# A change to a kernel

A Trainium2 kernel in Tile. Each change is traced through the code before it is run; then its result is given, and at the end why.

## The inputs

From the reference program:

~~~python
D_MODEL = 2048
BATCH = 1
SEQ = 512
DEPTH = 1
MIX_WIDTH = D_MODEL
ATTN_WIDTH = MIX_WIDTH // 2
SSM_WIDTH = MIX_WIDTH - ATTN_WIDTH
ATTN_HEAD_DIM = 128
ATTN_HEADS = ATTN_WIDTH // ATTN_HEAD_DIM
MOBA_BLOCK = 256
MOBA_TOPK = 3
Q_CHUNK = 32
SSM_HEAD_DIM = 64
SSM_HEADS = SSM_WIDTH // SSM_HEAD_DIM
SSM_GROUPS = 2
SSM_HEADS_PER_GROUP = SSM_HEADS // SSM_GROUPS
SSM_STATE = 128
SSM_CONV = 4
SSD_CHUNK = 128
XBC_WIDTH = SSM_WIDTH + 2 * SSM_GROUPS * SSM_STATE
IN_COLS = 3 * ATTN_WIDTH + SSM_WIDTH + XBC_WIDTH + SSM_HEADS
SPLIT_POINTS = (ATTN_WIDTH, 2 * ATTN_WIDTH, 3 * ATTN_WIDTH,
                3 * ATTN_WIDTH + SSM_WIDTH, 3 * ATTN_WIDTH + SSM_WIDTH + XBC_WIDTH)
D_FF = 5632
FFN_CONV = 3
EPS = 1e-6
kernel_name = "hymba_moba_ssd_convglu"
_drawn_inputs = setup_inputs
def setup_inputs(seed: int = 0) -> dict:
    key = jax.random.key(seed)
    ks = jax.random.split(key, 17)
    def nrm(k, shape, scale):
        return jax.random.normal(k, shape, jnp.float32) * scale
    x = nrm(ks[0], (BATCH, SEQ, D_MODEL), 1.0)
    norm1_w = 1.0 + nrm(ks[1], (DEPTH, D_MODEL), 0.02)
    w_in = nrm(ks[2], (DEPTH, D_MODEL, IN_COLS), D_MODEL ** -0.5)
    q_norm_w = 1.0 + nrm(ks[3], (DEPTH, ATTN_HEAD_DIM), 0.02)
    k_norm_w = 1.0 + nrm(ks[4], (DEPTH, ATTN_HEAD_DIM), 0.02)
    ssm_conv_w = nrm(ks[5], (DEPTH, SSM_CONV, XBC_WIDTH), SSM_CONV ** -0.5)
    ssm_conv_b = nrm(ks[6], (DEPTH, XBC_WIDTH), 0.02)
    dt0 = jnp.exp(jax.random.uniform(ks[7], (DEPTH, SSM_HEADS), jnp.float32,
                                     minval=math.log(1e-3), maxval=math.log(1e-1)))
    dt_bias = dt0 + jnp.log(-jnp.expm1(-dt0))
    a_log = jnp.log(jax.random.uniform(ks[8], (DEPTH, SSM_HEADS), jnp.float32, minval=1.0, maxval=16.0))
    d_skip = 1.0 + nrm(ks[9], (DEPTH, SSM_HEADS), 0.1)
    ssm_norm_w = 1.0 + nrm(ks[10], (DEPTH, SSM_WIDTH), 0.02)
    w_out = nrm(ks[11], (DEPTH, MIX_WIDTH, D_MODEL), MIX_WIDTH ** -0.5)
    norm2_w = 1.0 + nrm(ks[12], (DEPTH, D_MODEL), 0.02)
    w_up = nrm(ks[13], (DEPTH, D_MODEL, 2 * D_FF), D_MODEL ** -0.5)
    ffn_conv_w = nrm(ks[14], (DEPTH, FFN_CONV, 2 * D_FF), FFN_CONV ** -0.5)
    ffn_conv_b = nrm(ks[15], (DEPTH, 2 * D_FF), 0.02)
    w_down = nrm(ks[16], (DEPTH, D_FF, D_MODEL), D_FF ** -0.5)
    return {"x": x, "norm1_w": norm1_w, "w_in": w_in, "q_norm_w": q_norm_w, "k_norm_w": k_norm_w,
            "ssm_conv_w": ssm_conv_w, "ssm_conv_b": ssm_conv_b, "dt_bias": dt_bias, "a_log": a_log,
            "d_skip": d_skip, "ssm_norm_w": ssm_norm_w, "w_out": w_out, "norm2_w": norm2_w,
            "w_up": w_up, "ffn_conv_w": ffn_conv_w, "ffn_conv_b": ffn_conv_b, "w_down": w_down}
def setup_inputs(seed=0):
    import zlib
    import numpy as np
    out = dict(_drawn_inputs(seed))
    spreads = {}
    factors = {'norm1_w': 2.95,
     'q_norm_w': 8.0,
     'k_norm_w': 8.0,
     'ssm_conv_b': 3.015,
     'ssm_norm_w': 4.67,
     'norm2_w': 4.558,
     'ffn_conv_b': 4.542,
     'd_skip': 24.324}
    for name, (base, spread) in spreads.items():
        noise = np.random.default_rng([zlib.crc32(name.encode()), seed]).standard_normal(out[name].shape)
        drawn = base * np.exp(spread * noise) if base else spread * noise
        out[name] = __import__('jax').numpy.asarray(drawn.astype(out[name].dtype))
    for name, factor in factors.items():
        out[name] = (out[name] * factor).astype(out[name].dtype)
    return out
~~~

## The kernel

This version passes the check below.

~~~python
import math
from contextlib import ExitStack
import concourse.bass as bass
import concourse.tile as tile
from concourse import mybir
from concourse._compat import with_exitstack
import concourse._compat as _compat
def _warn_once_fixed(msg, *args, **kwargs):
    kwargs.pop("level", None)
    pass
_compat.warn_once_per_call_stack = _warn_once_fixed
_compat.log.warn_once_per_call_stack = _warn_once_fixed
try:
    import concourse.bass as _b
    _b.log.warn_once_per_call_stack = _warn_once_fixed
except Exception:
    pass
F32 = mybir.dt.float32
F32R = mybir.dt.float32r
BF = mybir.dt.bfloat16
AF = mybir.ActivationFunctionType
OP = mybir.AluOpType
AX = mybir.AxisListType
D = 2048
S = 512
NK = D // 128
DH = 128
NH = 8
FF = 5632
NQ = 4
FT = FF // 128 // NQ
EPS = 1e-6
NEG = -1e30
_PC, _n = {}, 0
for _name, _w in (("nw1", 16), ("nw2", 16), ("sw", 8), ("qw", 1), ("kw", 1), ("dtb", 16),
                  ("alog", 16), ("dskip", 16), ("scw", 48), ("scb", 12)):
    _PC[_name] = _n
    _n += _w
NPC = _n
_PC["fcw"], _PC["fcb"], NPF = 0, 264, 352
def plan():
    L = []
    def fm(c0):
        L.extend(("fm", c0, h) for h in range(2))
    XB = 4096
    L.extend(("wide", XB, k) for k in range(0, NK, 2))
    fm(XB + 1024), fm(XB + 1280)
    L.extend(("z0", h, k) for h in range(2) for k in range(0, NK, 2))
    def pair(p):
        h = 2 * p
        fm(h * DH), fm(1024 + h * DH), fm(h * DH + DH)
        L.extend(("v", p, k) for k in range(0, NK, 4))
        fm(1024 + h * DH + DH)
    pair(0), pair(1)
    for i in range(4):
        fm(XB + 512 + i * 128)
    fm(XB + 1024 + 128), fm(XB + 1280 + 128)
    L.extend(("wide", 3072 + 512, k) for k in range(0, NK, 2))
    pair(2), pair(3)
    return L
OK_ORDER = list(range(8, 16)) + list(range(8))
def layout(x, norm1_w, w_in, q_norm_w, k_norm_w, ssm_conv_w, ssm_conv_b, dt_bias, a_log,
           d_skip, ssm_norm_w, w_out, norm2_w, w_up, ffn_conv_w, ffn_conv_b, w_down):
    import numpy as np
    c = np.ascontiguousarray
    xT = c(x[0].T.reshape(NK, 128, S))
    W = w_in[0].reshape(NK, 128, -1)
    def pack(blk):
        return blk.transpose(1, 0, 2).reshape(128, -1)
    wi, wz = [], []
    for kind, a, k in plan():
        if kind == "fm":
            wi.append(pack(W[k * 8:k * 8 + 8, :, a:a + 128]))
        elif kind == "wide":
            wi.append(pack(W[k:k + 2, :, a:a + 512]))
        elif kind == "v":
            wi.append(pack(W[k:k + 4, :, 2048 + a * 256:2048 + a * 256 + 256]))
        else:
            blk = W[k:k + 2]
            if a == 0:
                blk = np.concatenate([blk[:, :, 3072:3072 + 248], blk[:, :, 5632:5648]], axis=2)
            else:
                blk = blk[:, :, 3072 + 248:3072 + 512]
            wz.append(pack(blk))
    wi, wz = c(np.stack(wi)), c(np.stack(wz))
    Wo = w_out[0].reshape(NK, 128, D)
    wo = c(np.stack([pack(Wo[OK_ORDER[k:k + 2], :, :512]) for k in range(0, NK, 2)]
                    + [pack(Wo[OK_ORDER[k:k + 8], :, j * 128:j * 128 + 128])
                       for j in range(4, NK) for k in (0, 8)]))
    Wu = w_up[0].reshape(2, 8, 128, 2, FF // 128, 128)
    wu = c(Wu.transpose(4, 3, 0, 2, 1, 5).reshape(-1, 128, 1024))
    Wd = w_down[0].reshape(NQ, FT, 128, NK, 128)
    Wd = Wd.transpose(0, 3, 2, 1, 4)
    wda = c(Wd[:, :, :, :8].reshape(NQ * NK, 128, 1024))
    wdb = c(Wd[:, :, :, 8:].reshape(NQ * NK, 128, 384))
    pp = np.zeros((128, NPC), x.dtype)
    pf = np.zeros((128, NPF), x.dtype)
    def put(name, arr, pp=pp):
        pp[:, _PC[name]:_PC[name] + arr.shape[1]] = arr
    put("nw1", norm1_w[0].reshape(16, 128).T)
    put("nw2", norm2_w[0].reshape(16, 128).T)
    put("sw", ssm_norm_w[0].reshape(8, 128).T)
    put("qw", q_norm_w[0][:, None])
    put("kw", k_norm_w[0][:, None])
    for n, a in (("dtb", dt_bias), ("alog", a_log), ("dskip", d_skip)):
        put(n, np.broadcast_to(a[0][None], (128, 16)))
    put("scw", ssm_conv_w[0].reshape(4, 12, 128).transpose(2, 1, 0).reshape(128, 48))
    put("scb", ssm_conv_b[0].reshape(12, 128).T)
    put("fcw", ffn_conv_w[0].reshape(3, 88, 128).transpose(2, 1, 0).reshape(128, 264), pf)
    put("fcb", ffn_conv_b[0].reshape(88, 128).T, pf)
    return {"xT": xT, "wi": wi, "wz": wz, "wo": wo, "wu": wu, "wda": wda, "wdb": wdb, "pp": pp, "pf": pf}
@with_exitstack
def body(ctx, tc, xT, wi, wz, wo, wu, wda, wdb, pp, pf, outT, dbg={}):
    nc = tc.nc
    V, A_, T, G = nc.vector, nc.scalar, nc.tensor, nc.gpsimd
    consts = ctx.enter_context(tc.tile_pool(name="consts", bufs=1))
    wpool = ctx.enter_context(tc.tile_pool(name="w", bufs=3))
    psum = ctx.enter_context(tc.tile_pool(name="psum", bufs=4, space=bass.MemoryType.PSUM))
    dram = ctx.enter_context(tc.tile_pool(name="scratch", bufs=1, space=bass.MemoryType.DRAM))
    work = ExitStack()
    wk = work.enter_context(tc.tile_pool(name="work", bufs=1))
    ctx.enter_context(tc.manual_schedule())
    def acc_tile():
        return psum.tile([128, 512], F32, name="acc", bufs=5)
    def sm_tile():
        return psum.tile([128, 512], F32, name="sm", bufs=3)
    RW = 1024
    pieces = []
    raw_q = []
    state = {"dma": 0, "split": 0}
    def add_chunk(src, width, cuts, uses):
        ci = len(raw_q)
        raw_q.append((src, width))
        o = 0
        for w, u in zip(cuts, uses):
            pieces.append((ci, o, w, u))
            o += w
    raws, his = {}, {}
    def issue_dma(upto):
        while state["dma"] <= min(upto, len(raw_q) - 1):
            ci = state["dma"]
            src, width = raw_q[ci]
            r = wpool.tile([128, RW], F32, name="raw")
            nc.sync.dma_start(r[:, :width], src)
            raws[ci] = r
            state["dma"] += 1
    def issue_split(upto):
        while state["split"] <= min(upto, len(pieces) - 1):
            i = state["split"]
            ci, o, w, _ = pieces[i]
            issue_dma(ci)
            h = wpool.tile([128, 528], F32R, name="hi")
            l = wpool.tile([128, 528], F32R, name="lo")
            src = raws[ci][:, o:o + w]
            A_.activation(h[:, :w], src, AF.Copy)
            V.tensor_tensor(l[:, :w], src, h[:, :w].bitcast(F32), op=OP.subtract)
            his[i] = (h, l)
            state["split"] += 1
    def dump(n, ap):
        if n in dbg:
            nc.sync.dma_start(dbg[n], ap)
    A = [consts.tile([128, S], F32R, name=f"A{k}") for k in range(NK)]
    B = [consts.tile([128, S], F32R, name=f"B{k}") for k in range(NK)]
    C = [consts.tile([128, S], F32, name=f"C{k}") for k in range(NK)]
    par = consts.tile([128, NPC], F32, name="par")
    identf = consts.tile([128, 128], F32, name="identf")
    identb = consts.tile([128, 128], BF, name="identb")
    tri = consts.tile([128, 128], F32, name="tri")
    ones = consts.tile([128, 128], F32, name="ones")
    maskb = consts.tile([128, 256], BF, name="maskb")
    rbc = consts.tile([128, S], F32, name="rbc")
    rstd = consts.tile([128, 4], F32, name="rstd")
    epsms = consts.tile([128, 4], F32, name="epsms")
    nhalf = consts.tile([128, 8], F32, name="nhalf")
    ebase = consts.tile([128, 1], F32, name="ebase")
    ea_log = consts.tile([128, 16], F32, name="ea_log")
    def pc(name, i=0, n=1):
        o = _PC[name] + i
        return (p2["par"] if name[0] == "f" else par)[:, o:o + n]
    def make_consts():
        G.memset(nhalf, -0.5)
        G.memset(ebase, math.e)
        G.memset(ones, 1.0)
        G.memset(tri, 1.0)
        G.memset(identf, 1.0)
        G.affine_select(tri, tri, pattern=[[1, 128]], base=0, channel_multiplier=-1,
                        compare_op=OP.is_ge, fill=0.0)
        G.affine_select(identf, identf, pattern=[[1, 128]], base=0, channel_multiplier=-1,
                        compare_op=OP.is_equal, fill=0.0)
        V.tensor_copy(identb, identf)
        V.tensor_tensor(maskb[:, :128], tri, identf, op=OP.subtract)
        V.tensor_scalar(maskb[:, :128], maskb[:, :128], NEG, None, op0=OP.mult)
        V.memset(maskb[:, 128:], NEG)
    def stat_mm(ssq):
        p = sm_tile()
        for t in range(4):
            T.matmul(p[:, t:t + 1], ssq[:, t * 128:(t + 1) * 128], ones[:, 0:1], start=True, stop=True)
        V.tensor_scalar(rstd, p[:, 0:4], 1.0 / D, EPS, op0=OP.mult, op1=OP.add)
    def stat_bc():
        p = sm_tile()
        for t in range(4):
            T.transpose(p[:, t * 128:(t + 1) * 128], rstd[:, t:t + 1].to_broadcast([128, 128]), identf)
        A_.activation(rbc, p, AF.Copy)
    def g_norm1(ssq):
        yield
        stat_mm(ssq)
        V.tensor_scalar(epsms, rstd, EPS, None, op0=OP.mult)
        G.tensor_tensor(rstd, rstd, nhalf[:, 0:4], op=OP.pow)
        G.tensor_tensor(ea_log, ebase.to_broadcast([128, 16]), pc("alog", 0, 16), op=OP.pow)
        yield
        stat_bc()
        st["n1"] = True
    def tmp():
        return wk.tile([128, 516], F32, name="t", bufs=5)
    u_t = wk.tile([128, 516], F32, name="u")
    st = {}
    gens = []
    def spawn(g, every=1):
        next(g)
        gens.append([g, every, -1])
    def advance():
        for e in gens:
            e[2] += 1
        slow = [e for e in gens if e[1] > 1 and e[2] >= e[1]]
        slow = max(slow, key=lambda e: e[2]) if slow else None
        for e in list(gens):
            if e is slow or (e[1] == 1 and e[2] >= 1):
                e[2] = 0
                try:
                    next(e[0])
                except StopIteration:
                    gens.remove(e)
    locks = set()
    def lock(n):
        while n in locks:
            yield
        locks.add(n)
    def ssm_group(g):
        return dict(xs=wk.tile([128, 4, 512], F32, name="xs"),
                    Bf=wk.tile([128, S], F32, name="Bf"), Bt=wk.tile([128, 4, 128], F32, name="Bt"),
                    Cf=wk.tile([128, S], F32, name="Cf"), sz=wk.tile([128, 4, 512], F32, name="sz"))
    def g_conv(acc, ci, sg, kind, fi):
        V.tensor_tensor(u_t[:, 3:515], acc, rbc, op=OP.mult)
        t = tmp()
        A_.activation(t[:, :S], u_t[:, 3:515], AF.Identity, bias=pc("scb", ci), scale=pc("scw", ci * 4 + 3))
        for j in range(3):
            V.scalar_tensor_tensor(t[:, :S], u_t[:, j:j + S], pc("scw", ci * 4 + j), t[:, :S],
                                   op0=OP.mult, op1=OP.add)
        yield
        if kind == "xs":
            s = tmp()[:, :S]
        else:
            s = sg[kind]
        A_.activation(s, t[:, :S], AF.Silu)
        yield
        yield
        if kind == "Cf":
            return
        p = sm_tile()
        for c in range(4):
            T.transpose(p[:, c * 128:(c + 1) * 128], s[:, c * 128:(c + 1) * 128], identf)
        dst = sg["xs"][:, :, fi * 128:(fi + 1) * 128] if kind == "xs" else sg["Bt"]
        A_.activation(dst, p.rearrange("p (c f) -> p c f", c=4), AF.Copy)
    dtr = wk.tile([128, 4, 16], F32, name="dtr")
    loga = wk.tile([128, 4, 16], F32, name="loga")
    def g_dt():
        yield
        f = lambda x: x.rearrange("p a b -> p (a b)")
        d = f(dtr)
        xde = wk.tile([128, 512], F32, name="xde")
        na, e, s, s2, q = (xde[:, i * 64:(i + 1) * 64] for i in range(5))
        V.scalar_tensor_tensor(na, d, -1.0, d, op0=OP.mult, op1=OP.min)
        G.tensor_tensor(e, ebase.to_broadcast([128, 64]), na, op=OP.pow)
        for _ in range(4):
            yield
        V.tensor_scalar(s, e, 2.0, None, op0=OP.add)
        V.reciprocal(s, s)
        V.tensor_tensor(s, e, s, op=OP.mult)
        V.tensor_tensor(s2, s, s, op=OP.mult)
        V.tensor_scalar(q, s2, 1.0 / 17, None, op0=OP.mult)
        for n in (15, 13, 11, 9, 7, 5, 3):
            V.scalar_tensor_tensor(q, q, 1.0 / n, s2, op0=OP.add, op1=OP.mult)
        V.scalar_tensor_tensor(q, q, 1.0, s, op0=OP.add, op1=OP.mult)
        V.tensor_scalar(d, d, 0.0, None, op0=OP.max)
        V.scalar_tensor_tensor(d, q, 2.0, d, op0=OP.mult, op1=OP.add)
        V.scalar_tensor_tensor(loga, dtr, -1.0, ea_log[:, None, :].to_broadcast([128, 4, 16]),
                               op0=OP.mult, op1=OP.mult)
        st["dt"] = True
    def g_ssm(g, sg):
        while "dt" not in st or "sz%d" % g not in st:
            yield
        hs = slice(g * 8, g * 8 + 8)
        acs = wk.tile([128, 4, 8], F32, name="acs")
        ex = wk.tile([128, 3, 4, 8], F32, name="ex")
        la = wk.tile([128, 4, 8], F32, name="la")
        V.tensor_copy(la, loga[:, :, hs])
        yield
        p = sm_tile()
        for i, m in enumerate((tri, ones)):
            T.matmul(p[:, i * 32:(i + 1) * 32], m, la.rearrange("p a b -> p (a b)"), start=True, stop=True)
        fl = lambda i: ex[:, i].rearrange("p a b -> p (a b)")
        V.tensor_copy(acs.rearrange("p a b -> p (a b)"), p[:, :32])
        V.tensor_copy(fl(2), p[:, 32:64])
        V.tensor_copy(fl(0), p[:, :32])
        V.tensor_tensor(fl(1), fl(2), fl(0), op=OP.subtract)
        A_.activation(ex, ex, AF.Exp)
        h = wk.tile([128, 512], F32, name="h")
        yield
        pr = sm_tile()
        T.transpose(pr[:32, :128], acs.rearrange("p a b -> p (a b)"), identf)
        row = wk.tile([32, 128], F32, name="row")
        V.tensor_copy(row, pr[:32, :128])
        drow = dram.tile([4, 8, 128], F32, name="drow%d" % g)
        nc.sync.dma_start(drow.rearrange("a b c -> (a b) c"), row)
        pb = sm_tile()
        for c in range(4):
            cs = slice(c * 128, (c + 1) * 128)
            T.matmul(pb[:, cs], sg["Bf"][:, cs], sg["Cf"][:, cs], start=True, stop=True)
        cbm = sg["Bf"].rearrange("p (a b) -> p a b", a=4)
        V.tensor_tensor(cbm, pb.rearrange("p (a b) -> p a b", a=4), tri[:, None, :].to_broadcast([128, 4, 128]),
                        op=OP.mult)
        bc = lambda x: x[:, :, None].to_broadcast([128, 8, 64])
        hv = lambda x: x.rearrange("p (a b) -> p a b", a=8)
        for c in range(4):
            cs = slice(c * 128, (c + 1) * 128)
            E = [wk.tile([128, 4, 128], F32, name="E", bufs=2) for _ in range(2)]
            for i in range(2):
                nc.sync.dma_start(E[i], drow[c:c + 1, 4 * i:4 * i + 4, :].to_broadcast([128, 4, 128]))
            yield
            yield
            for hh in range(8):
                V.tensor_scalar(E[hh // 4][:, hh % 4, :], E[hh // 4][:, hh % 4, :],
                                acs[:, c, hh:hh + 1], 0.0, op0=OP.subtract, op1=OP.min)
            for i in range(2):
                A_.activation(E[i], E[i], AF.Exp)
            yield
            xdt = wk.tile([128, 512], F32, name="xdt")
            xde = wk.tile([128, 512], F32, name="xde")
            V.tensor_tensor(hv(xdt), hv(sg["xs"][:, c, :]), bc(dtr[:, c, hs]), op=OP.mult)
            for i in range(2):
                V.tensor_tensor(E[i], E[i], cbm[:, c:c + 1, :].to_broadcast([128, 4, 128]), op=OP.mult)
            if c < 3:
                V.tensor_tensor(hv(xde), hv(xdt), bc(ex[:, 1, c, :]), op=OP.mult)
            yield
            yield
            pd = sm_tile()
            for hh in range(8):
                T.matmul(pd[:, hh * 64:(hh + 1) * 64], E[hh // 4][:, hh % 4, :],
                         xdt[:, hh * 64:(hh + 1) * 64], start=True, stop=True)
            y = wk.tile([128, 512], F32, name="y")
            V.tensor_tensor(hv(y), hv(sg["xs"][:, c, :]), bc(pc("dskip", g * 8, 8)), op=OP.mult)
            V.tensor_tensor(y, y, pd, op=OP.add)
            if c > 0:
                po = sm_tile()
                T.matmul(po, sg["Cf"][:, cs], h, start=True, stop=True)
                t = tmp()[:, :S]
                V.tensor_tensor(hv(t), hv(po), bc(ex[:, 0, c, :]), op=OP.mult)
                V.tensor_tensor(y, y, t, op=OP.add)
            if c < 3:
                ps = sm_tile()
                T.matmul(ps, sg["Bt"][:, c, :], xde, start=True, stop=True)
                if c == 0:
                    A_.activation(h, ps, AF.Copy)
                else:
                    V.tensor_tensor(hv(h), hv(h), bc(ex[:, 2, c, :]), op=OP.mult)
                    V.tensor_tensor(h, h, ps, op=OP.add)
            yield
            V.tensor_tensor(y, y, sg["sz"][:, c, :], op=OP.mult)
            t = tmp()[:, :S]
            ss = wk.tile([128, 1], F32, name="ss", bufs=2)
            A_.activation(t, y, AF.Square, accum_out=ss)
            V.tensor_scalar(ss, ss, 1.0 / 512, EPS, op0=OP.mult, op1=OP.add)
            G.tensor_tensor(ss, ss, nhalf[:, 0:1], op=OP.pow)
            V.tensor_scalar(y, y, ss, None, op0=OP.mult)
            yield
            yield
            pt = sm_tile()
            for f in range(4):
                T.transpose(pt[:, f * 128:(f + 1) * 128], y[:, f * 128:(f + 1) * 128], identf)
            for f in range(4):
                i = g * 4 + f
                A_.activation(C[8 + i][:, cs], pt[:, f * 128:(f + 1) * 128], AF.Copy, scale=pc("sw", i))
        st["ssm%d" % g] = True
    def g_q(acc, hd):
        qh = wk.tile([128, S], F32R, name="qh", bufs=2)
        ql = wk.tile([128, S], F32R, name="ql", bufs=2)
        A_.activation(qh, acc, AF.Copy, scale=pc("qw"))
        V.scalar_tensor_tensor(ql, acc, pc("qw"), qh.bitcast(F32), op0=OP.mult, op1=OP.subtract)
        sq = tmp()[:, :S]
        A_.activation(sq, acc, AF.Square)
        hd["q"] = (qh, ql)
        yield
        scq = wk.tile([128, 4], F32, name="scq", bufs=3)
        p = sm_tile()
        for t in range(4):
            T.matmul(p[:, t:t + 1], sq[:, t * 128:(t + 1) * 128], ones[:, 0:1], start=True, stop=True)
        V.scalar_tensor_tensor(scq, p[:, 0:4], 1.0 / DH, epsms, op0=OP.mult, op1=OP.add)
        G.tensor_tensor(scq, scq, nhalf[:, 0:4], op=OP.pow)
        V.tensor_scalar(scq, scq, DH ** -0.5, None, op0=OP.mult)
        hd["scq"] = scq
    def g_head(acc, hd):
        kt = wk.tile([128, S], F32, name="kt")
        A_.activation(kt, acc, AF.Copy, scale=pc("kw"))
        sq = tmp()[:, :S]
        A_.activation(sq, acc, AF.Square)
        yield
        rk = wk.tile([128, 4], F32, name="rk", bufs=2)
        p = sm_tile()
        for t in range(4):
            T.matmul(p[:, t:t + 1], sq[:, t * 128:(t + 1) * 128], ones[:, 0:1], start=True, stop=True)
        V.scalar_tensor_tensor(rk, p[:, 0:4], 1.0 / DH, epsms, op0=OP.mult, op1=OP.add)
        G.tensor_tensor(rk, rk, nhalf[:, 0:4], op=OP.pow)
        yield
        yield from lock("kh")
        p = sm_tile()
        for t in range(4):
            T.transpose(p[:, t * 128:(t + 1) * 128], rk[:, t:t + 1].to_broadcast([128, 128]), identf)
        kh = wk.tile([128, S], F32R, name="kh")
        kl = wk.tile([128, S], F32R, name="kl")
        V.tensor_tensor(kt, kt, p, op=OP.mult)
        A_.activation(kh, kt, AF.Copy)
        V.tensor_tensor(kl, kt, kh.bitcast(F32), op=OP.subtract)
        qh, ql = hd["q"]
        for half in range(2):
            yield
            w = 256 * (half + 1)
            nb_ = half + 1
            Pt = [wk.tile([128, 512], F32, name="P", bufs=2) for _ in range(nb_)]
            def pv(i):
                return Pt[i][:, :w] if half else Pt[0][:, i * 256:(i + 1) * 256]
            ps = [sm_tile() for _ in range(nb_)]
            def sv(i):
                return ps[i][:, :w] if half else ps[0][:, i * 256:(i + 1) * 256]
            mx = wk.tile([128, 2], F32, name="mx", bufs=2)
            sm = wk.tile([128, 2], F32, name="sum", bufs=2)
            nb = wk.tile([128, 2], F32, name="nb", bufs=2)
            for i in range(2):
                qs = slice((2 * half + i) * 128, (2 * half + i + 1) * 128)
                T.matmul(sv(i), qh[:, qs], kh[:, :w], start=True, stop=False)
                T.matmul(sv(i), qh[:, qs], kl[:, :w], start=False, stop=False)
                T.matmul(sv(i), ql[:, qs], kh[:, :w], start=False, stop=False)
                o = w - 256 + 128 * i
                T.matmul(sv(i)[:, o:], identb, maskb[:, :w - o], start=False, stop=True)
                if half:
                    V.reduce_max(mx[:, i:i + 1], sv(i), axis=AX.X)
            if not half:
                V.reduce_max(mx, ps[0].rearrange("p (a b) -> p a b", a=2), axis=AX.X)
            V.scalar_tensor_tensor(nb, mx, -1.0, hd["scq"][:, 2 * half:2 * half + 2], op0=OP.mult, op1=OP.mult)
            for i in range(2):
                t = 2 * half + i
                A_.activation(pv(i), sv(i), AF.Exp, bias=nb[:, i:i + 1], scale=hd["scq"][:, t:t + 1],
                              accum_out=sm[:, i:i + 1])
            V.reciprocal(sm, sm)
            for i in range(2):
                V.tensor_scalar(pv(i), pv(i), sm[:, i:i + 1], None, op0=OP.mult)
            if half:
                locks.discard("kh")
            yield
            yield from lock("PT")
            ph = wk.tile([128, 4, 256], F32R, name="PTh")
            pl = wk.tile([128, 4, 256], F32R, name="PTl")
            for b2 in range(nb_):
                p = sm_tile()
                for b in range(2):
                    for i in range(2):
                        T.transpose(p[:, b * 256 + i * 128:b * 256 + (i + 1) * 128],
                                    pv(i)[:, (2 * b2 + b) * 128:(2 * b2 + b + 1) * 128], identf)
                hv = ph[:, 2 * b2:2 * b2 + 2, :].rearrange("p a b -> p (a b)")
                A_.activation(hv, p, AF.Copy)
                V.tensor_tensor(pl[:, 2 * b2:2 * b2 + 2, :].rearrange("p a b -> p (a b)"), p,
                                hv.bitcast(F32), op=OP.subtract)
            yield
            while "v" not in hd["pair"]:
                yield
            vh, vl = hd["pair"]["v"]
            po = sm_tile()
            hc = slice((hd["i"] % 2) * 128, (hd["i"] % 2) * 128 + 128)
            nkb = 2 * nb_
            for b in range(nkb):
                T.matmul(po[:, :256], vh[:, b, hc], ph[:, b, :], start=b == 0, stop=False)
                T.matmul(po[:, :256], vh[:, b, hc], pl[:, b, :], start=False, stop=False)
                T.matmul(po[:, :256], vl[:, b, hc], ph[:, b, :], start=False, stop=b == nkb - 1)
            locks.discard("PT")
            A_.activation(C[hd["i"]][:, half * 256:(half + 1) * 256], po[:, :256], AF.Copy)
        st["head%d" % hd["i"]] = True
    def mm3(out, ah, al, bh, bl, first, last):
        T.matmul(out, ah, bh, start=first, stop=False)
        T.matmul(out, ah, bl, start=False, stop=False)
        T.matmul(out, al, bh, start=False, stop=last)
    def fm_uses(R, k0, nks, nk_tot, box, done):
        uses = []
        for nk in nks:
            def use(h, l, k0=k0, nk=nk):
                if k0 == 0:
                    box["acc"] = acc_tile()
                for kk in range(nk):
                    k = k0 + kk
                    rh, rl = R(k)
                    mm3(box["acc"], h[:, kk * 128:(kk + 1) * 128], l[:, kk * 128:(kk + 1) * 128], rh, rl,
                        k == 0, k == nk_tot - 1)
                if k0 + nk == nk_tot:
                    done(box["acc"])
            uses.append(use)
            k0 += nk
        return uses
    def wide_use(R, k, box, done, pre=None):
        def use(h, l):
            if pre is not None:
                pre(k)
            if k == 0:
                box["acc"] = [acc_tile() for _ in range(4)]
            rh, rl = R(k)
            for t in range(4):
                ts_ = slice(t * 128, (t + 1) * 128)
                mm3(box["acc"][t], h[:, ts_], l[:, ts_], rh, rl, k == 0, k == NK - 1)
                if k == NK - 1:
                    done(t, box["acc"][t])
        return use
    def tok_use(k0, nk, cols, box, done):
        def use(h, l):
            if k0 == 0:
                box["acc"] = [acc_tile() for _ in range(4)]
            edge = k0 == 0 or k0 + nk == NK
            order = [(kk, t) for t in range(4) for kk in range(nk)] if edge else \
                    [(kk, t) for kk in range(nk) for t in range(4)]
            for kk, t in order:
                k = k0 + kk
                ts_ = slice(t * 128, (t + 1) * 128)
                cc = slice(kk * cols, (kk + 1) * cols)
                o = box["acc"][t][:, :cols]
                T.matmul(o, A[k][:, ts_], h[:, cc], start=k == 0, stop=False)
                T.matmul(o, A[k][:, ts_], l[:, cc], start=False, stop=False)
                T.matmul(o, B[k][:, ts_], h[:, cc], start=False, stop=k == NK - 1)
                if k == NK - 1:
                    done(t, box["acc"][t])
        return use
    XR = lambda k: (A[k], B[k])
    ssq_box = {}
    def load_x(k):
        t = tmp()[:, :S]
        nc.sync.dma_start(t, xT[k])
        ssq_box[k] = t
    def prep_x(k):
        t = ssq_box.pop(k)
        A_.activation(A[k], t, AF.Copy, scale=pc("nw1", k))
        V.scalar_tensor_tensor(B[k], t, pc("nw1", k), A[k].bitcast(F32), op0=OP.mult, op1=OP.subtract)
        if k == 0:
            ssq_box["s"] = wk.tile([128, S], F32, name="y")
            A_.activation(ssq_box["s"], t, AF.Square)
        else:
            A_.activation(t, t, AF.Square)
            V.tensor_tensor(ssq_box["s"], ssq_box["s"], t, op=OP.add)
    sgs = {}
    ii = [0, 0]
    def next_src(kind):
        j = 1 if kind == "z0" else 0
        src = (wz if j else wi)[ii[j]]
        ii[j] += 1
        return src
    def add_fm(done):
        box = {}
        for h in range(2):
            add_chunk(next_src("fm"), 1024, [512, 512], fm_uses(XR, 8 * h, [4, 4], NK, box, done))
    def conv_done(g, kind, ci, fi=0):
        def done(acc):
            if g not in sgs:
                sgs[g] = ssm_group(g)
            spawn(g_conv(acc, ci, sgs[g], kind, fi))
        return done
    def wide(done, srcs, R, pre=None, tok=False):
        box = {}
        for k in range(0, NK, 2):
            mk = (lambda kk: tok_use(kk, 1, 512, box, done)) if tok else \
                 (lambda kk: wide_use(R, kk, box, done, pre))
            add_chunk(srcs(k), 1024, [512, 512], [mk(k), mk(k + 1)])
    def first_pre(k):
        if k + 4 < NK:
            load_x(k + 4)
        if k + 3 < NK:
            prep_x(k + 3)
        if k == NK - 2:
            spawn(g_norm1(ssq_box["s"]))
    first_acc = {}
    def g_first():
        while "n1" not in st:
            yield
        for t in range(4):
            spawn(g_conv(first_acc[t], t, sgs[0], "xs", t))
            yield
            yield
    def done_first(t, acc):
        first_acc[t] = acc
        if t == 3:
            sgs[0] = ssm_group(0)
            spawn(g_first())
    wide(done_first, lambda k: next_src("wide"), XR, pre=first_pre)
    add_fm(conv_done(0, "Bf", 8))
    add_fm(conv_done(0, "Cf", 10))
    def z0_done(half):
        def done(t, acc):
            sz = sgs[0]["sz"]
            if half == 0:
                V.scalar_tensor_tensor(dtr[:, t, :], acc[:, 248:264], rstd[:, t:t + 1], pc("dtb", 0, 16),
                                       op0=OP.mult, op1=OP.add)
                A_.activation(sz[:, t, 0:248], acc[:, 0:248], AF.Silu, scale=rstd[:, t:t + 1])
                if t == 3:
                    spawn(g_dt())
            else:
                A_.activation(sz[:, t, 248:512], acc[:, 0:264], AF.Silu, scale=rstd[:, t:t + 1])
                if t == 3:
                    st["sz0"] = True
                    spawn(g_ssm(0, sgs[0]))
        return done
    for half in range(2):
        box = {}
        for k in range(0, NK, 2):
            add_chunk(next_src("z0"), 528, [528], [tok_use(k, 2, 264, box, z0_done(half))])
    def add_pair(p):
        pr = {}
        hds = [{"i": 2 * p + i, "pair": pr} for i in range(2)]
        add_fm(lambda acc: spawn(g_q(acc, hds[0]), 2))
        add_fm(lambda acc: spawn(g_head(acc, hds[0]), 2))
        add_fm(lambda acc: spawn(g_q(acc, hds[1]), 2))
        box, vb = {}, {}
        def v_done(t, acc):
            if t == 0:
                vb["v"] = (wk.tile([128, 4, 256], F32R, name="vh"), wk.tile([128, 4, 256], F32R, name="vl"))
            vh, vl = vb["v"]
            A_.activation(vh[:, t, :], acc[:, :256], AF.Copy, scale=rstd[:, t:t + 1])
            V.scalar_tensor_tensor(vl[:, t, :], acc[:, :256], rstd[:, t:t + 1], vh[:, t, :].bitcast(F32),
                                   op0=OP.mult, op1=OP.subtract)
            if t == 3:
                pr["v"] = vb["v"]
        for k in range(0, NK, 4):
            add_chunk(next_src("v"), 1024, [512, 512],
                      [tok_use(k, 2, 256, box, v_done), tok_use(k + 2, 2, 256, box, v_done)])
        add_fm(lambda acc: spawn(g_head(acc, hds[1]), 2))
    add_pair(0)
    add_pair(1)
    for i in range(4):
        add_fm(conv_done(1, "xs", 4 + i, i))
    add_fm(conv_done(1, "Bf", 9))
    add_fm(conv_done(1, "Cf", 11))
    def z1_done(t, acc):
        A_.activation(sgs[1]["sz"][:, t, :], acc, AF.Silu, scale=rstd[:, t:t + 1])
        if t == 3:
            st["sz1"] = True
            spawn(g_ssm(1, sgs[1]))
    wide(z1_done, lambda k: next_src("wide"), XR, tok=True)
    add_pair(2)
    add_pair(3)
    def split_mix(i):
        k = OK_ORDER[i]
        name = "ssm%d" % ((k - 8) // 4) if k >= 8 else "head%d" % k
        while name not in st:
            advance()
        dump("mix%d" % k, C[k])
        A_.activation(A[i], C[k], AF.Copy)
        V.tensor_tensor(B[i], C[k], A[i].bitcast(F32), op=OP.subtract)
        nc.sync.dma_start(C[k], xT[k])
    p2 = {}
    def phase2():
        while gens:
            advance()
        work.close()
        pool = ctx.enter_context(tc.tile_pool(name="work2", bufs=1))
        p2["pool"] = pool
        p2["D1"] = [pool.tile([128, S], F32R, name=f"D1_{k}") for k in range(NK)]
        p2["D2"] = [pool.tile([128, S], F32R, name=f"D2_{k}") for k in range(NK)]
        p2["par"] = pool.tile([128, NPF], F32, name="par2")
        nc.sync.dma_start(p2["par"], pf)
        p2["ssq"] = pool.tile([128, S], F32, name="ssq2")
        p2["ug"] = pool.tile([128, 516], F32, name="ug")
        p2["uv"] = pool.tile([128, 516], F32, name="uv")
        V.memset(p2["ug"][:, 0:2], 0.0)
        V.memset(p2["uv"][:, 0:2], 0.0)
    def tmp2():
        return p2["pool"].tile([128, S], F32, name="t2", bufs=5)
    def g_norm2():
        yield
        yield
        stat_mm(p2["ssq"])
        G.tensor_tensor(rstd, rstd, nhalf[:, 0:4], op=OP.pow)
        yield
        stat_bc()
        st["n2"] = True
    def g_x2(acc, j):
        if "pool" not in p2:
            phase2()
        V.tensor_tensor(C[j], acc, C[j], op=OP.add)
        yield
        dump("x2_%d" % j, C[j])
        A_.activation(p2["D1"][j], C[j], AF.Copy, scale=pc("nw2", j))
        V.scalar_tensor_tensor(p2["D2"][j], C[j], pc("nw2", j), p2["D1"][j].bitcast(F32),
                               op0=OP.mult, op1=OP.subtract)
        if j == 0:
            A_.activation(p2["ssq"], C[j], AF.Square)
        else:
            q = tmp2()
            A_.activation(q, C[j], AF.Square)
            V.tensor_tensor(p2["ssq"], p2["ssq"], q, op=OP.add)
        if j == NK - 1:
            spawn(g_norm2())
    def out_first(t, acc):
        spawn(g_x2(acc, t))
    MR = lambda k: (A[k], B[k])
    out_start = len(pieces)
    wide(out_first, lambda k: wo[k // 2], MR)
    for j in range(4, NK):
        box = {}
        for h in range(2):
            add_chunk(wo[8 + (j - 4) * 2 + h], 1024, [512, 512],
                      fm_uses(MR, 8 * h, [4, 4], NK, box, lambda acc, j=j: spawn(g_x2(acc, j))))
    X2 = lambda k: (p2["D1"][k], p2["D2"][k])
    def g_up(acc, ci, which, fb, ti):
        while "n2" not in st:
            yield
        u = p2["ug" if which == 0 else "uv"]
        V.tensor_tensor(u[:, 2:514], acc, rbc, op=OP.mult)
        t = tmp2()
        A_.activation(t, u[:, 2:514], AF.Identity, bias=pc("fcb", ci), scale=pc("fcw", ci * 3 + 2))
        for j in range(2):
            V.scalar_tensor_tensor(t, u[:, j:j + S], pc("fcw", ci * 3 + j), t, op0=OP.mult, op1=OP.add)
        yield
        if which == 0:
            fb["s"] = tmp2()
            A_.activation(fb["s"], t, AF.Silu)
            return
        V.tensor_tensor(t, fb["s"], t, op=OP.mult)
        A_.activation(A[ti], t, AF.Copy)
        V.tensor_tensor(B[ti], t, A[ti].bitcast(F32), op=OP.subtract)
    GR = lambda k: (A[k], B[k])
    def down_done(q, j):
        def done(acc):
            V.tensor_tensor(C[j], acc, C[j], op=OP.add)
            if q == NQ - 1:
                nc.sync.dma_start(outT[j], C[j])
        return done
    for q in range(NQ):
        for ti in range(FT):
            fb = {}
            for which in range(2):
                ft = q * FT + ti
                box = {}
                done = lambda acc, ci=which * (FF // 128) + ft, which=which, fb=fb, ti=ti: \
                    spawn(g_up(acc, ci, which, fb, ti))
                for h in range(2):
                    add_chunk(wu[(ft * 2 + which) * 2 + h], 1024, [512, 512],
                              fm_uses(X2, 8 * h, [4, 4], NK, box, done))
        for j in range(0, NK, 2):
            bx = [{}, {}]
            for jj in range(2):
                add_chunk(wda[q * NK + j + jj], 1024, [512, 512],
                          fm_uses(GR, 0, [4, 4], FT, bx[jj], None))
            for jj in range(2):
                add_chunk(wdb[q * NK + j + jj], 384, [384],
                          fm_uses(GR, 8, [3], FT, bx[jj], down_done(q, j + jj)))
    load_x(0)
    nc.sync.dma_start(par, pp)
    issue_dma(0)
    for k in range(1, 4):
        load_x(k)
    make_consts()
    V.memset(u_t[:, 0:3], 0.0)
    prep_x(0)
    issue_split(0)
    prep_x(1)
    issue_split(1)
    prep_x(2)
    issue_split(2)
    mix_at = {}
    for j in range(NK):
        mix_at.setdefault(j - (3 if j < 14 else 2), []).append(j)
    for i, (ci, o, w, use) in enumerate(pieces):
        issue_dma(ci + 3)
        use(*his.pop(i))
        issue_split(i + 3)
        for j in mix_at.get(i - out_start, ()):
            split_mix(j)
        advance()
    while gens:
        advance()
    if "pool" not in p2:
        work.close()
_DRAM = ["xT", "wi", "wz", "wo", "wu", "wda", "wdb", "pp", "pf"]
def kernel(**inputs):
    import numpy as _np
    import concourse.bacc as _bacc
    import concourse.tile as _tile
    from concourse.bass_utils import run_bass_kernel_spmd as _run
    nc = _bacc.Bacc("TRN2", target_bir_lowering=False, num_devices=1)
    arrays = layout(**{k: _np.asarray(v) for k, v in inputs.items()})
    args = [nc.dram_tensor(n, arrays[n].shape, mybir.dt.from_np(arrays[n].dtype), kind="ExternalInput").ap()
            for n in _DRAM]
    args.append(nc.dram_tensor("outT", (NK, 128, S), F32, kind="ExternalOutput").ap())
    with _tile.TileContext(nc) as tc:
        body(tc, *args)
    r = _run(nc, [arrays], core_ids=[0])
    y = r.results[0]["outT"].reshape(D, S)
    return _np.ascontiguousarray(y.T)[None]
~~~

## The check

Each version is built for the chip and then run in the instruction-level simulator with its race detector on. The run must end, and the outputs must be finite and agree with the reference within bounds. A version can fail by a data race, a semaphore race, a deadlock, NaN or inf, wrong values, a read of memory that it has not written, or a refusal by the build. The simulator fills memory that was never written with NaN and refuses most reads of bytes that still belong to an earlier tile. Tile gives a tile its slot at its first write; tiles of one tag take their slots in the order in which the code first writes them, while other ready work may be reordered; a deadlock over slots is found when the kernel is built.

## Change 1, to the kernel above

~~~diff
--- before.py
+++ after.py
@@ -109,10 +109,43 @@
     put("fcw", ffn_conv_w[0].reshape(3, 88, 128).transpose(2, 1, 0).reshape(128, 264), pf)
     put("fcb", ffn_conv_b[0].reshape(88, 128).T, pf)
     return {"xT": xT, "wi": wi, "wz": wz, "wo": wo, "wu": wu, "wda": wda, "wdb": wdb, "pp": pp, "pf": pf}
+class Paced:
+    def __init__(self, eng, key, clk):
+        self.eng, self.key, self.clk = eng, key, clk
+    def cost(self, name, out, args):
+        n = 1
+        for d in out.shape[1:]:
+            n *= d
+        if self.key == "pe":
+            if name == "transpose":
+                return 0.11
+            return (max(n * 1.7, 200) if args[0].dtype == F32 else max(n * 0.42, 55)) / 1000
+        if self.key == "act":
+            return 0.2 + 0.84 * n / 1000
+        if self.key == "pool":
+            return 0.5 + 0.17 * n
+        if name in ("tensor_scalar", "tensor_copy"):
+            return 0.08 + 0.6 * n / 1000
+        if name == "reduce_max":
+            n = 512
+        return 0.08 + 1.05 * n / 1000
+    def __getattr__(self, name):
+        fn = getattr(self.eng, name)
+        def call(out, *args, **kw):
+            c = self.clk
+            t = c[self.key]
+            if c["last"][0] != self.key and self.key != "pe":
+                t = max(t, c["last"][1])
+            c[self.key] = t + self.cost(name, out, args)
+            c["last"] = (self.key, c[self.key])
+            return fn(out, *args, **kw)
+        return call
 @with_exitstack
 def body(ctx, tc, xT, wi, wz, wo, wu, wda, wdb, pp, pf, outT, dbg={}):
     nc = tc.nc
-    V, A_, T, G = nc.vector, nc.scalar, nc.tensor, nc.gpsimd
+    clk = {"pe": 0.0, "act": 0.0, "dve": 0.0, "pool": 0.0, "last": ("pe", 0.0)}
+    V, A_, T, G = (Paced(e, k, clk) for e, k in
+                   ((nc.vector, "dve"), (nc.scalar, "act"), (nc.tensor, "pe"), (nc.gpsimd, "pool")))
     consts = ctx.enter_context(tc.tile_pool(name="consts", bufs=1))
     wpool = ctx.enter_context(tc.tile_pool(name="w", bufs=3))
     psum = ctx.enter_context(tc.tile_pool(name="psum", bufs=4, space=bass.MemoryType.PSUM))
@@ -125,6 +158,7 @@
     def sm_tile():
         return psum.tile([128, 512], F32, name="sm", bufs=3)
     RW = 1024
+    BEHIND = 3.0
     pieces = []
     raw_q = []
     state = {"dma": 0, "split": 0}
@@ -135,7 +169,7 @@
         for w, u in zip(cuts, uses):
             pieces.append((ci, o, w, u))
             o += w
-    raws, his = {}, {}
+    raws, his, ready = {}, {}, {}
     def issue_dma(upto):
         while state["dma"] <= min(upto, len(raw_q) - 1):
             ci = state["dma"]
@@ -152,9 +186,11 @@
             h = wpool.tile([128, 528], F32R, name="hi")
             l = wpool.tile([128, 528], F32R, name="lo")
             src = raws[ci][:, o:o + w]
+            clk["last"] = ("pe", clk["pe"])
             A_.activation(h[:, :w], src, AF.Copy)
             V.tensor_tensor(l[:, :w], src, h[:, :w].bitcast(F32), op=OP.subtract)
             his[i] = (h, l)
+            ready[i] = clk["dve"]
             state["split"] += 1
     def dump(n, ap):
         if n in dbg:
@@ -215,21 +251,25 @@
     u_t = wk.tile([128, 516], F32, name="u")
     st = {}
     gens = []
-    def spawn(g, every=1):
-        next(g)
-        gens.append([g, every, -1])
-    def advance():
-        for e in gens:
-            e[2] += 1
-        slow = [e for e in gens if e[1] > 1 and e[2] >= e[1]]
-        slow = max(slow, key=lambda e: e[2]) if slow else None
+    def spawn(g, urgent=False):
+        step([g, 0.0, urgent])
+    def step(e):
+        clk["last"] = ("pe", clk["pe"])
+        old = clk["pe"], clk["act"], clk["dve"], clk["pool"]
+        try:
+            next(e[0])
+        except StopIteration:
+            if e in gens:
+                gens.remove(e)
+            return
+        if old != (clk["pe"], clk["act"], clk["dve"], clk["pool"]):
+            e[1] = max(clk[k] for k in ("pe", "act", "dve", "pool") if k != "pool" or clk[k] != old[3]) + 0.3
+        if e not in gens:
+            gens.append(e)
+    def advance(force=False):
         for e in list(gens):
-            if e is slow or (e[1] == 1 and e[2] >= 1):
-                e[2] = 0
-                try:
-                    next(e[0])
-                except StopIteration:
-                    gens.remove(e)
+            if force or e[2] or (clk["pe"] >= e[1] and max(clk["act"], clk["dve"]) < clk["pe"] + BEHIND):
+                step(e)
     locks = set()
     def lock(n):
         while n in locks:
@@ -579,7 +619,7 @@
         if k + 3 < NK:
             prep_x(k + 3)
         if k == NK - 2:
-            spawn(g_norm1(ssq_box["s"]))
+            spawn(g_norm1(ssq_box["s"]), True)
     first_acc = {}
     def g_first():
         while "n1" not in st:
@@ -592,7 +632,7 @@
         first_acc[t] = acc
         if t == 3:
             sgs[0] = ssm_group(0)
-            spawn(g_first())
+            spawn(g_first(), True)
     wide(done_first, lambda k: next_src("wide"), XR, pre=first_pre)
     add_fm(conv_done(0, "Bf", 8))
     add_fm(conv_done(0, "Cf", 10))
@@ -618,9 +658,9 @@
     def add_pair(p):
         pr = {}
         hds = [{"i": 2 * p + i, "pair": pr} for i in range(2)]
-        add_fm(lambda acc: spawn(g_q(acc, hds[0]), 2))
-        add_fm(lambda acc: spawn(g_head(acc, hds[0]), 2))
-        add_fm(lambda acc: spawn(g_q(acc, hds[1]), 2))
+        add_fm(lambda acc: spawn(g_q(acc, hds[0])))
+        add_fm(lambda acc: spawn(g_head(acc, hds[0])))
+        add_fm(lambda acc: spawn(g_q(acc, hds[1])))
         box, vb = {}, {}
         def v_done(t, acc):
             if t == 0:
@@ -634,7 +674,7 @@
         for k in range(0, NK, 4):
             add_chunk(next_src("v"), 1024, [512, 512],
                       [tok_use(k, 2, 256, box, v_done), tok_use(k + 2, 2, 256, box, v_done)])
-        add_fm(lambda acc: spawn(g_head(acc, hds[1]), 2))
+        add_fm(lambda acc: spawn(g_head(acc, hds[1])))
     add_pair(0)
     add_pair(1)
     for i in range(4):
@@ -653,7 +693,7 @@
         k = OK_ORDER[i]
         name = "ssm%d" % ((k - 8) // 4) if k >= 8 else "head%d" % k
         while name not in st:
-            advance()
+            advance(True)
         dump("mix%d" % k, C[k])
         A_.activation(A[i], C[k], AF.Copy)
         V.tensor_tensor(B[i], C[k], A[i].bitcast(F32), op=OP.subtract)
@@ -661,7 +701,7 @@
     p2 = {}
     def phase2():
         while gens:
-            advance()
+            advance(True)
         work.close()
         pool = ctx.enter_context(tc.tile_pool(name="work2", bufs=1))
         p2["pool"] = pool
@@ -773,13 +813,14 @@
         mix_at.setdefault(j - (3 if j < 14 else 2), []).append(j)
     for i, (ci, o, w, use) in enumerate(pieces):
         issue_dma(ci + 3)
+        clk["pe"] = max(clk["pe"], ready.get(i, 0.0))
         use(*his.pop(i))
         issue_split(i + 3)
         for j in mix_at.get(i - out_start, ()):
             split_mix(j)
         advance()
     while gens:
-        advance()
+        advance(True)
     if "pool" not in p2:
         work.close()
 _DRAM = ["xT", "wi", "wz", "wo", "wu", "wda", "wdb", "pp", "pf"]
~~~

### Trace

1. The diff, hunk by hunk.
- `Paced` wraps the four engines and adds a modelled cost to `clk` per call. It touches no buffer.
- `BEHIND = 3.0`, `ready`: Python state only.
- `issue_split` records `ready[i]`; same `hi`/`lo` instructions.
- `spawn`/`step`/`advance`: a generator is stepped when `clk["pe"] >= e[1]` and act and dve are under pe + 3. This alters the program order of every generator stage: tags `t` (5), `sm` (3), `acc` (5), `t2` (5), `kt`, `kh`, `qh`, `Bf`, and the readers of A/B.
- `g_norm1`, `g_first` become urgent. `g_q`, `g_head` lose `every=2`.
- `split_mix`, `phase2` and the tail use `advance(True)`.
- Main loop: `clk["pe"] = max(clk["pe"], ready.get(i, 0.0))` before `use`.

2. The wrapper. Every call passes `out` first and positionally. For pe, `args[0].dtype` is the stationary AP. `stat_mm`, `mm3` and `tok_use` all pass it positionally. `fn` gets the same arguments, so operands are unchanged.

3. What the old order gave. `spawn` ran `next(g)` with counter -1. The advance of the same piece raised it to 0, and, with `every=1`, the advance of the next piece ran stage two. The new code has no such bound: stage two waits on clocks alone.

4. Steady clocks. A weight piece of 512 columns costs pe 12 × 0.215 = 2.58, act 0.63 and dve 0.618. The split resets `last` to pe, so its act starts no earlier than pe: act ≥ pe + 0.63, dve ≥ pe + 1.25 after each split. A stage that spends more than 1.75 of dve beyond that closes the gate for one advance.

5. First wide block. `prep_x(k+3)` costs act 1.26 and dve 1.24 per piece, chained: act, dve, act, dve gives about 2.5, and the split adds about 0.63. pe adds 2.58. At piece 0 the prologue has already taken dve to about 12 while pe is 0. `ready[i]` pulls pe up to the time split i ended, three pieces back. The vector clock stays ahead through piece 12. `g_norm1` is spawned urgent at piece 14, is stepped by that piece's advance (`stat_mm`), and is stepped at piece 15 (`stat_bc`, `st["n1"]`). `g_first` follows it in `gens`, so it spawns conv 0 at the advance of piece 15.

6. `rstd` ordering. `ssq` is complete at `prep_x(15)` (piece 12), before `stat_mm`. `rbc` is written before any `g_conv` reads it. That closes.

7. g_first and slots. It spawns conv t at pieces 15, 17, 19, 21. Bf accumulates over pieces 16–19 in the fifth `acc` slot. Cf takes a slot at 20, and conv 0 freed one at 15. z0 asks for four at piece 24, when all first stages (last: Cf at 23) are issued. The `acc` tag holds.

8. Tag `t` in the convs. Stage one takes one `t` and costs dve 0.618 × 4 = 2.47 plus act 0.63, about 3.1 chained. So after any spawn, dve exceeds pe + 3, and e[1] lies at least 3.4 ahead. Spawns fall at 15, 17, 19 (two), 21, 23: six convs, 15 of dve, plus 9 splits 5.6, against pe 9 × 2.58 = 23. With the chaining gaps the gate is closed on most of these advances. Are more than five `t` live? Six stage-one tiles by piece 23 would need one stage two in between. An xs stage two frees `t` only after taking `s`, a further `t`. With pe = P at the end of piece 15: split to dve P+1.25, `stat_bc` pe P+0.44, act about P+1.3, conv 0 ends about P+4.4, e[1] P+4.7. Piece 16: pe P+3.0, not due. Piece 17: pe P+5.6, split dve P+6.85. `g_first` precedes conv 0 in `gens` and spawns conv 1: dve P+9.95 > P+8.6, conv 0 blocked. Piece 18: pe P+8.2, split dve P+10.6 < P+11.2, so conv 0 runs its Silu and `t0` is released; `s0` is live with `t1`.

9. Continuing. Piece 19: pe P+10.8, conv Bf spawned, dve P+13.9, split P+14.5, conv 2 spawned, P+17.6; all blocked. Piece 20: pe P+13.4, dve P+18.2, blocked. Piece 21: pe P+15.9, dve P+18.8, conv 3 spawned, P+21.9. Live: s0, t1, tBf, t2, t3, which is five. Piece 22: ready[22] = P+14.5; pe P+18.5, dve P+22.5 > P+21.5, blocked. Piece 23: ready[23] = P+18.2 gives no lift; pe P+21.1. `done` spawns conv Cf, whose stage one does `t = tmp()` and `A_.activation(t[:, :S], ...)`. That is a sixth live tile of a five-slot tag.

10. Recheck of the margins in 8–9, since they decide. P is set by pe after `ready[15]`; if dve is far enough ahead at piece 15, the gates close more, and piece 18 would also block. Then t0, t1, tBf, t2, t3 are five, and tCf is still the sixth. In the step 8 case, could conv 1 also step at 18? Its e[1] is about P+10.25 against pe P+8.2: no. Could s0 be released? It needs two further steps after 18 (`yield`, `yield`, then transposes). At 19 conv 2 is spawned first. At 20 the excess is 4.8 against 3. At 21 `g_first` is first in the list and raises the excess to 6. At 22 the excess is 4. None opens. With the smallest possible lag, conv 0 is still not due at 16 (3.0 < about 4.4), and at 17 the split floor pe+1.25 plus 3.1 blocks it. At 20 the floor is pe19 + 3.1 + 0.62 + 3.1 + 0.62 − 2.58 = 4.9; at 22 it is 4.9 + 0.62 + 3.1 + 0.62 − 5.16 = 4.0. The count of six stands.

11. Does the sixth tile deadlock? The five holders are released by: transposes of s0 on T, and Silu of t1, tBf, t2, t3 on `A_`, all written later than the Cf activation on `A_`. The xs Silus each write a new `t`, behind tCf in tag order. The Bf Silu writes `sg["Bf"]` and needs no `t`; the s0 transposes need only `sm` and `identf`. If the scheduler could hoist either, a slot would free. The kernel runs under `tc.manual_schedule()`, whose definition is not printed. If it keeps program order, the Bf Silu sits behind the blocked activation on ScalarE, whose queue is strict FIFO. The s0 transposes follow pieces 24 onward on T; piece 27 needs the split issued at 24, whose act copy sits behind the blocked one. They come two steps from s0's state, at pieces 25 and 26 at the earliest (excess at 23 and 24 is above 3). So T might still reach them; the margin is narrow. At 25, though, conv 1, 2 and 3 Silus request more `t` on `A_`, each releasing its own input only once it has a slot, and the slot that s0 frees goes to tCf.

12. Later places. In `g_up`, ti = 10 with which = 1 has e[1] about pe + 2.5 + 0.3 or more, above one 2.58 piece. Its second stage writes `A[10]`, `B[10]` after the second advance; the first `wdb` use comes four pieces on, so this likely closes. `g_x2(15)` stage two writes `D1[15]`, read at the fourth `wu` piece; it is due after about one piece. `g_head` reads `hd["scq"]` late. In the heads, `kt` (one slot), `qh` (two) and `t` face the same unbounded delays, with `g_ssm` loading dve heavily.

13. Weighing. The instructions are unchanged, and only program order moves. The `t` tag is oversubscribed at piece 23. Further single-slot tags are exposed afterwards. A slot cycle found at build comes before any stale read of A/B. The forecast is a deadlock.

Verdict before the run: it deadlocks (chance of passing: 17 in 100).

### Result

The version deadlocked.

~~~text
DeadlockException: Deadlock detected!
Tile t_724 (needed by I-725, InstActivation from kernel.py::141) is waiting for a slot of tag 't' (without tag= or offset=, a tile's tag is its name) of pool 'work' (bufs=5); all of that tag's slots are held by t_599, t_622, t_637, t_647, t_688.
Tile raw_804 (needed by I-805, InstDMACopy from kernel.py::178) is waiting for a slot of tag 'raw' (without tag= or offset=, a tile's tag is its name) of pool 'w' (bufs=3); all of that tag's slots are held by raw_693, raw_733, raw_767.
If the tiles on a line above must be live at the same time, raise bufs= for their tag or give some of them another tag.
  line 837, in kernel: with _tile.TileContext(nc) as tc:
~~~

## Trying a fix

Steps 8 to 11 found this fault: `t_724` is the sixth live tile of tag `t`, and its five holders await stages written later; `raw_804` belongs to the stall. Convolutions must drain every advance. Some other reused tags get explicit waits for their last readers, since the clocks set no fixed bound.

~~~diff
--- before.py
+++ after.py
@@ -271,4 +271,7 @@
             if force or e[2] or (clk["pe"] >= e[1] and max(clk["act"], clk["dve"]) < clk["pe"] + BEHIND):
                 step(e)
+    def until(name):
+        while name not in st:
+            advance(True)
     locks = set()
     def lock(n):
@@ -461,4 +464,5 @@
         A_.activation(kh, kt, AF.Copy)
         V.tensor_tensor(kl, kt, kh.bitcast(F32), op=OP.subtract)
+        st["kt%d" % hd["i"]] = True
         qh, ql = hd["q"]
         for half in range(2):
@@ -496,4 +500,5 @@
             if half:
                 locks.discard("kh")
+                st["kh%d" % hd["i"]] = True
             yield
             yield from lock("PT")
@@ -604,7 +609,9 @@
     def conv_done(g, kind, ci, fi=0):
         def done(acc):
+            if g:
+                until("ssm0")
             if g not in sgs:
                 sgs[g] = ssm_group(g)
-            spawn(g_conv(acc, ci, sgs[g], kind, fi))
+            spawn(g_conv(acc, ci, sgs[g], kind, fi), True)
         return done
     def wide(done, srcs, R, pre=None, tok=False):
@@ -626,5 +633,5 @@
             yield
         for t in range(4):
-            spawn(g_conv(first_acc[t], t, sgs[0], "xs", t))
+            spawn(g_conv(first_acc[t], t, sgs[0], "xs", t), True)
             yield
             yield
@@ -659,10 +666,18 @@
         pr = {}
         hds = [{"i": 2 * p + i, "pair": pr} for i in range(2)]
-        add_fm(lambda acc: spawn(g_q(acc, hds[0])))
-        add_fm(lambda acc: spawn(g_head(acc, hds[0])))
-        add_fm(lambda acc: spawn(g_q(acc, hds[1])))
+        def start(gen, hd, flag, back):
+            def done(acc):
+                if hd["i"] >= back:
+                    until("%s%d" % (flag, hd["i"] - back))
+                spawn(gen(acc, hd))
+            return done
+        add_fm(start(g_q, hds[0], "kh", 2))
+        add_fm(start(g_head, hds[0], "kt", 1))
+        add_fm(start(g_q, hds[1], "kh", 2))
         box, vb = {}, {}
         def v_done(t, acc):
             if t == 0:
+                for i in range(2 * p):
+                    until("head%d" % i)
                 vb["v"] = (wk.tile([128, 4, 256], F32R, name="vh"), wk.tile([128, 4, 256], F32R, name="vl"))
             vh, vl = vb["v"]
@@ -675,5 +690,5 @@
             add_chunk(next_src("v"), 1024, [512, 512],
                       [tok_use(k, 2, 256, box, v_done), tok_use(k + 2, 2, 256, box, v_done)])
-        add_fm(lambda acc: spawn(g_head(acc, hds[1])))
+        add_fm(start(g_head, hds[1], "kt", 1))
     add_pair(0)
     add_pair(1)
~~~

Urgent convolutions release `t` within three advances, so about three are live. The waits put the last uses of `qh`, `kt`, `vh` and the first group's `xs` before their next writers; every awaited stage can finish because its `v` is already written. No buffer grows. Remaining risks are the clock-paced stages of `g_x2` and `g_up`, which by the modelled costs run one or two pieces before `D1[15]` and `A[10]` are read. Chance of passing: 77 in 100.

The patched version passed the check.

The pass confirms that the deadlock over `t` is gone, though the patched version was not run on a chip. Making convolutions urgent cures it and gives up their pacing; "must drain every advance" overstates, since any delay short enough to keep at most five `t` tiles live would do. The `until` waits were not tested alone and may add more order than needed. "its `v` is already written" does not fit `ssm0`, which needs none. "one or two pieces before" is false: by the costs those stages run about three pieces before the reads.

## Why change 1 failed

The rule comes from `bufs=5` in `tmp()` and from the check's text: at a first write of a `t` while five others hold the slots, one of those holders must be able to finish without it. The passing kernel's `advance` guaranteed this by cadence: a convolution's Silu came one piece after a spawn from `conv_done` and two after one from `g_first`. The two `spawn(g_conv(...), True)` lines restore such a bound.

On a chip. The build stops while the instructions are being ordered, so no program exists and nothing reaches a chip.

The trace in hindsight. Step 9 decided it, and its figures hold: `ready[19]` is about P+5.0 and does not lift pe. Step 5's "about 12 while pe is 0" is false: five 128-column GpSimd calls at 22.3 each take dve past 111 and the prologue ends with it near 124, and `ready[0]` lifts pe to about 118 before the first `use`; the figures counted from P do not change. Step 3's one piece holds for spawns with `every=1` made in `use`; a conv spawned by `g_first` inside `advance` waited two. Step 11's piece 27 is one too late: `issue_split(i + 3)` at piece 23 follows the blocked activation, so piece 26 already lacks its split. Step 11 rested on the unprinted `tc.manual_schedule()`. The message settles that neither s0's transposes nor the Bf Silu freed a slot. Step 12's four pieces to the first `wdb` use are five, since two `wda` chunks of two pieces each come between. The patched version leaves `g_up` and `g_x2` paced, and it passed.

To carry over. When a change replaces a fixed generator cadence with a clock gate, count for each pool tag the tiles taken before a `yield` and released after it. Check that the tiles live at once, over all the generators that can be spawned while the gate stays closed, cannot exceed `bufs`.
